# A change to a kernel

A Trainium2 kernel in raw Bass. Each change is traced through the code before it is run; then its result is given, and at the end why.

## The inputs

From the reference program:

~~~python
D_MODEL = 1024
BATCH = 1
SEQ = 1024
DEPTH = 1
DEC_BATCH = 1
DEC_SEQ = 256
PAST_LEN = 128
D_MIX = D_MODEL
HY_WIDTH = D_MIX // 2
HY_STREAMS = 3
SHORT_CONV = 3
FILT_BANDS = 16
FILT_EMB = 1 + 2 * FILT_BANDS
FILT_HIDDEN = 64
DECAY_TARGET = 1e-2
FAST_DECAY_PCT = 0.3
SLOW_DECAY_PCT = 1.5
N_HEADS = 8
QK_NOPE = 64
QK_ROPE = 32
QK_DIM = QK_NOPE + QK_ROPE
V_DIM = 64
MLA_WIDTH = N_HEADS * V_DIM
Q_LORA = 256
KV_LORA = 128
ROPE_THETA = 10000.0
Q_BLOCK = 128
D_FF = 4 * D_MODEL
PLE_DIM = 256
EPS = 1e-6
IN_COLS = HY_STREAMS * HY_WIDTH + Q_LORA + KV_LORA + QK_ROPE
kernel_name = "hymba_hyena_mla_encoder"
F32 = jnp.float32
~~~

The reference program's inputs, by name, type and shape:

~~~text
x_prompt: float32 [1, 1024, 1024]
x_sample: float32 [1, 256, 1024]
p_prompt: float32 [1, 1, 1024, 256]
p_sample: float32 [1, 1, 256, 256]
attn_norm_w: float32 [1, 1024]
w_in: float32 [1, 1024, 1952]
conv_w: float32 [1, 3, 1536]
conv_b: float32 [1, 1536]
filt_w1: float32 [1, 33, 64]
filt_b1: float32 [1, 64]
filt_freq: float32 [1, 64]
filt_w2: float32 [1, 64, 64]
filt_b2: float32 [1, 64]
filt_w3: float32 [1, 64, 1024]
filt_bias: float32 [1, 512]
q_a_norm_w: float32 [1, 256]
w_q_b: float32 [1, 256, 768]
kv_a_norm_w: float32 [1, 128]
w_kv_b: float32 [1, 128, 1024]
q_norm_w: float32 [1, 96]
k_norm_w: float32 [1, 96]
hy_out_norm_w: float32 [1, 512]
mla_out_norm_w: float32 [1, 512]
w_out: float32 [1, 1024, 1024]
mlp_norm_w: float32 [1, 1024]
w_mlp1: float32 [1, 1024, 4096]
w_mlp2: float32 [1, 4096, 1024]
w_ple_gate: float32 [1, 1024, 1024]
w_ple_proj: float32 [1, 256, 1024]
ple_norm_w: float32 [1, 1024]
~~~

## The kernel

This version passes the check below. Parts that the changes do not touch are left out, as marked.

~~~python
import math
from contextlib import ExitStack
import numpy as np
import concourse.bass as bass
from concourse import mybir
F32 = mybir.dt.float32
F32R = mybir.dt.float32r
ALU = mybir.AluOpType
ACT = mybir.ActivationFunctionType
AX = mybir.AxisListType
P = 128
D = 1024
LP, LS = 1024, 256
T = LP + LS
KD = D // P
HW = 512
CT = HW // P
NH, ROPE, QK = 8, 32, 96
EPS = 1e-6
BANK = 512
TOKENS = [(0, 512), (512, 512), (1024, 256)]
TZ = T + 1
SEG = [(0, 0, LP), (LP + 1, LP, LS)]
B_IN = 0
B_ATT = B_IN + 16
B_OUT = B_ATT + 9
# ... lines 27 to 42 left out
PARAMS = [("attn_norm", 8), ("mlp_norm", 8), ("ple_norm", 8), ("hy_norm", 4), ("mla_norm", 4),
          ("q_a", 2), ("kv_a", 1), ("conv", 48), ("filt_bias", 4), ("q_norm", 1), ("k_norm", 1),
          ("kr_norm", 1), ("filt_b1", 1), ("filt_freq", 1), ("filt_b2", 1), ("eps", 1)]
PCOL, _n = {}, 0
for _name, _w in PARAMS:
# ... lines 48 to 53 stand in the diff
class Steps:
    def __init__(self, eng, sem):
        self.eng, self.sem, self.start, self.count = eng, sem, 0, 0
# ... lines 57 to 61 left out
    def link(self, ins):
        self.did(ins)
        self.settle()
    def enter(self, i, per):
        self.before, self.per = self.start + self.count, per
# ... lines 67 to 70 left out
def build(nc, A, OUT):
    with ExitStack() as ctx:
        def sem(name):
            return ctx.enter_context(nc.semaphore(name))
# ... lines 75 to 77 left out
        def at(name, cols, offset, dt=F32, parts=P):
            assert offset % 32 == 0 and offset + 4 * cols <= SLAB - 32, (name, offset + 4 * cols)
            return nc.alloc_sbuf_tensor_at(name, [parts, cols], dt, offset=BASE + offset)
        TB, GB = 4 * T, 4 * BANK
        PRM, LSUM, NMAX, CON, RING = 0, 384, 704, 736, 1760
        R1 = RING + 6 * 4096
        R2 = R1 + 16 * TB
        ZB = -(-CT * 4 * TZ // 32) * 32
# ... lines 86 to 91 left out
        qms = at("qms", 20, R4 + 8 * TB + 224)
        mhalf = at("mhalf", 10, R4 + 8 * TB + 320)
        root = at("root", 20, R4 + 8 * TB)
        rinv = at("rinv", 20, R4 + 8 * TB + 96)
        gmax = at("gmax", 2, R4 + 8 * TB + 192)
        ones, ident = con[:, 0:P], con[:, P:2 * P]
        wst = [at(f"wst{s}", 1024, RING + 4096 * s) for s in range(2)]
        wh = [at(f"wh{s}", 1024, RING + 4096 * (2 + s), F32R) for s in range(2)]
        wl = [at(f"wl{s}", 1024, RING + 4096 * (4 + s), F32R) for s in range(2)]
        def tok(t, k):
            return t[:, k * T:(k + 1) * T]
        def par(name, k=0):
            return prm[:, PCOL[name] + k:PCOL[name] + k + 1]
        SMALL = R4 + 8 * TB
        msx, epsx, eps2x, epsq, rxi, kvv, kvf = [
            at(n, 10, SMALL + 384 + 64 * k)
            for k, n in enumerate(["msx", "epsx", "eps2x", "epsq", "rxi", "kvv", "kvf"])]
# ... lines 109 to 111 left out
        XL = at("XL", KD * T, R1 + KD * TB, F32R)
        feat = at("feat", T, R3, parts=66)
        farg = at("farg", T, R3 + TB)
# ... lines 115 to 123 stand in the diff
        rx = at("rx", T, R2)
        hraw = at("hraw", TZ + 2, R2 + 5120)
        x1c = at("x1c", TZ, R2 + 10272)
        x0c = at("x0c", CT * TZ, R2)
        zc = at("zc", CT * TZ, R2 + ZB)
# ... lines 129 to 132 left out
        tb = at("tb", 8 * BANK, R2 + ZB)
        tab = [at("tab0", 1024, R2 + 15424), at("tab1", 1024, R2 + ZB + 16384)]
        kfr = [at("kfr0", 3 * BANK, R3 + 2048), at("kfr1", 3 * BANK, R3 + 10240)]
        quad = at("quad", 2 * BANK, R3 + 16384)
        ct = at("ct", 5 * BANK, R2 + 5120)
        yt = at("yt", 4 * T, R2 + ZB)
        latk = at("latk", T, R3 + 2 * TB)
        latr = at("latr", T, R2 + 15392)
        latq = [at("latq0", T, R3), at("latq1", T, R1 + 8 * TB)]
        kvsq = at("kvsq", T, R3)
        kvdiag = at("kvdiag", T, R3 + TB)
        lqsq = [at(f"lqsq{s}", T, R1 + (10 + 2 * s) * TB) for s in range(2)]
        zg = [at(f"zg{k}", T, R1 + (7 + 2 * k) * TB) for k in range(CT)]
        xg = [at(f"xg{k}", T, R4 + [0, 1, 4, 5][k] * TB) for k in range(CT)]
        om = x0c
        kroped, krsq, tabq = [at(n, T, R3 + k * TB) for k, n in enumerate(["kroped", "krsq", "tabq"])]
# ... lines 149 to 171 left out
        vs0 = at("vs0", 10 * 256, R2 + ZB, F32R)
        vs_ = [vs0, vs]
        linv = at("linv", T, R1 + 15 * TB, parts=NH)
        dsq, dss, drc, dt = [at(n, T, R3 + k * TB) for k, n in enumerate(["dsq", "dss", "drc", "dt"])]
        X = at("X", KD * T, R4)
        xhl = at("xhl", 8 * T, R2, F32R)
        xh = [tok(xhl, k) for k in range(4)] + [tok(XH, k) for k in range(4)]
        xl = [tok(xhl, 4 + k) for k in range(4)] + [tok(XL, k) for k in range(4)]
        HH = [tok(XH, 4 + k) for k in range(4)]
        HL = [tok(XL, 4 + k) for k in range(4)]
        rest = at("rest", 16 * T, R1)
        rmix = [at("rhy", T, R2 + 7 * TB), at("rmla", T, R2 + 3 * TB)]
        pp = [tok(rest, 4 + k) for k in range(4)] + [tok(rest, 12 + k) for k in range(4)]
        pst = [drc, dss]
        ps = ctx.enter_context(nc.psum_tensor("ps", [P, 8 * BANK], F32))
        def acc(j):
            s = j % 2 * 3 * BANK
            return ps[:, s:s + T]
        def bank(k, n=BANK):
            return ps[:, k * BANK:k * BANK + n]
        def sub(t, k):
            return t[:, k * P:(k + 1) * P]
        prm_in, filt_in, decay_in = sem("prm_in"), sem("filt_in"), sem("decay_in")
        w_in0, w_in1 = sem("w_in0"), sem("w_in1")
        w_loaded = [w_in0, w_in1]
# ... lines 197 to 212 stand in the diff
            sem(n) for n in ("x_dead", "kv_sq", "kv_mm", "kv_var", "kvf_ready", "kv_sp", "lat_n")]
        lr_ready, lq_sq, lq_mm, epsq_ready = [sem(n) for n in ("lr_ready", "lq_sq", "lq_mm", "epsq_ready")]
        lat_hi, lat_lo, con2_in, ctab_in, gt_ready = [
# ... lines 216 to 220 left out
        qs_mm, qs_ev, rinv_ready, half_ready = [sem(n) for n in ("qs_mm", "qs_ev", "rinv_ready", "half_ready")]
# ... lines 222 to 259 left out
        def _(sp):
# ... lines 261 to 263 left out
            def load_next(b, slot):
                sp.wait_ge(w_lo, b - 1)
                load_block(b, slot)
            def load_att(b):
                sp.wait_ge(w_lo, b - 1)
                sp.dma_start(wst[b % 2][:, 0:BANK], A["wb"][b][:, 0:BANK]).then_inc(w_loaded[b % 2], 16)
# ... lines 270 to 278 left out
            def store_z(c):
                sp.wait_ge(z_mul, c + 1)
                for q, o, n in SEG:
                    sp.dma_start(A["zs"][c][:, o:o + n], zc[:, c * TZ + q:c * TZ + q + n]).then_inc(zs_out, 16)
            def store_x0(c):
                sp.wait_ge(conv_done, 9 + c)
                for q, o, n in SEG:
                    sp.dma_start(A["xs"][c][:, o:o + n], x1c[:, q:q + n]).then_inc(x0_out, 16)
# ... lines 287 to 289 left out
                sp.dma_start(tab[n % 2][:, :], A["tab"][ORDER[n]]).then_inc(tab_in[n % 2], 16)
            def load_kf(n):
                if n >= 2:
# ... lines 293 to 298 stand in the diff
            load_block(B_IN, 0)
# ... lines 300 to 312 stand in the diff
            load_next(B_IN + 5, 1)
            sp.wait_ge(filt_mm, 22)
            load_ktab(0)
            load_ktab(1)
            load_tab(0)
            load_next(B_IN + 6, 0)
            load_next(B_IN + 7, 1)
            load_next(B_IN + 8, 0)
# ... lines 321 to 323 left out
            load_next(B_IN + 9, 1)
# ... lines 325 to 327 left out
            load_next(B_IN + 10, 0)
# ... lines 329 to 334 left out
            load_next(B_IN + 11, 1)
            store_z(3)
            load_next(B_IN + 12, 0)
# ... lines 338 to 375 left out
            for c in range(CT):
                sp.wait_ge(hz_ready, c + 1)
                sp.dma_start(A["hz"][c], tok(yt, c)).then_inc(hz_out, 16)
# ... lines 379 to 381 left out
            for k in range(CT):
                for q, o, n in SEG:
                    sp.dma_start(zc[:, k * TZ + q:k * TZ + q + n], A["hz"][k][:, o:o + n]).then_inc(hz_in[k], 16)
# ... lines 385 to 388 left out
            for k in range(KD):
                sp.dma_start(tok(X, k), tok(A["xT"], k)).then_inc(xr_in[k], 16)
# ... lines 391 to 394 left out
            for k in range(2):
                sp.dma_start(pst[k][:, :], tok(A["pT"], k)).then_inc(pst_in, 16)
# ... lines 397 to 406 left out
        def _(act):
            fn = nc.scalar.activation
            def split(b, free=None, landed=None):
                act.wait_ge(w_loaded[b % 2], 16 * (b // 2 + 1) if landed is None else landed)
                if free is not None:
                    act.wait_ge(*free)
                fn(wh[b % 2][:, :], wst[b % 2][:, :], ACT.Copy).then_inc(w_hi, 1)
            def split_in(i, per, b, free):
                split(b, free, i * (8 * per) + 16 * (b // 2 + 1))
            def split_att(b, free=None):
                act.wait_ge(w_loaded[b % 2], 16 * (b // 2 + 1))
                if free is not None:
                    act.wait_ge(*free)
                fn(wh[b % 2][:, 0:BANK], wst[b % 2][:, 0:BANK], ACT.Copy).then_inc(w_hi, 1)
# ... lines 421 to 433 stand in the diff
                if u == 0 and c:
                    act.wait_ge(z_mul, c)
                if i == 8:
                    act.wait_ge(z_mul, CT)
                if i > 8:
                    act.wait_ge(x0_out, 32 * c)
                fn(conv_out(i), hraw[:, 1:1 + TZ], ACT.Identity, bias=tap(i, 3), scale=tap(i, 1)).then_inc(h_lin, 1)
# ... lines 441 to 448 left out
            def inverse_out(u):
# ... lines 450 to 452 left out
                for h in range(2):
                    ins = fn(kb(YMAP[2 * g + h])[:, 256 * half:256 * half + 256].rearrange("p (c b) -> p c b", c=2),
                             src[:, :, h, :], ACT.Copy)
# ... lines 456 to 479 stand in the diff
            split_at(6)
            middle_tap(4)
            spectrum_out(0)
# ... lines 483 to 512 left out
            fn(kvsq[:, :], acc(J_IN + 12), ACT.Square).then_inc(kv_sq, 1)
            act.wait_ge(acc_free, J_IN + 12)
            fn(latk[:, :], acc(J_IN + 12), ACT.Identity, scale=par("kv_a")).then_inc(acc_free, 1)
# ... lines 516 to 518 left out
            fn(latr[:, :], acc(J_IN + 13), ACT.Copy).then_inc(acc_free, 1)
# ... lines 520 to 523 left out
            fn(tok(LH, 2), latk[:, :], ACT.Copy).then_inc(lat_hi, 1)
            for k in range(2):
                act.wait_ge(mm_done, J_IN + 15 + k)
                act.wait_ge(x_dead, 6)
                fn(tok(LH, k), acc(J_IN + 14 + k), ACT.Identity, scale=par("q_a", k)).then_inc(lat_hi, 1)
                fn(lqsq[k][:, :], acc(J_IN + 14 + k), ACT.Square).then_inc(lq_sq, 1)
                fn(latq[k][:, :], acc(J_IN + 14 + k), ACT.Identity, scale=par("q_a", k)).then_inc(acc_free, 1)
            split_att(B_ATT + 1, (mm_done, J_IN + 16))
            def key_parts(pair):
# ... lines 533 to 535 left out
                fn(ksq[pair][:, :], acc(J_K + pair), ACT.Square).then_inc(k_sq, 1)
# ... lines 537 to 540 left out
                for q, o, n in SEG:
                    ins = fn(om[:, pair * TZ + q:pair * TZ + q + n], acc(J_K + pair)[:, o:o + n], ACT.Identity,
                             scale=par("k_norm"))
                ins.then_inc(acc_free, 1)
            act.wait_ge(lr_ready, 1)
            fn(krsq[:, :], latr[:, :], ACT.Square).then_inc(kr_t, 1)
# ... lines 547 to 549 left out
            fn(kroot[:, :], acc(J_K + 4)[:, 0:80], ACT.Sqrt, bias=par("eps"), scale=1.0 / QK).then_inc(k_rt, 1)
# ... lines 551 to 558 left out
            fn(kinv, acc(J_K + 5)[0:NH, :], ACT.Copy).then_inc(kinv_ready, 1)
# ... lines 560 to 566 left out
            def query_square(j, i):
# ... lines 568 to 571 left out
                fn(qsq[:, o:o + n], bank(7, n), ACT.Square).then_inc(c_sq, 1)
# ... lines 573 to 597 left out
            def exponentials(n):
# ... lines 599 to 605 left out
                fn(ex[n % 2][:, 0:w], ps[:, n % 2 * 1024:n % 2 * 1024 + w], ACT.Exp,
                   bias=nmax[:, n % 2:n % 2 + 1], scale=rinv[:, h % 2 * 10 + t:h % 2 * 10 + t + 1],
                   accum_out=lsum[:, t * NH + h:t * NH + h + 1]).then_inc(s_exp, 1)
# ... lines 609 to 644 left out
            def side_root(q, n):
                act.wait_ge(side_mm, 3 * q + 1)
                fn(root[:, 0:10], bank(6)[:, 0:10], ACT.Sqrt, bias=par("eps"), scale=1.0 / n).then_inc(n_rt, 1)
# ... lines 648 to 670 left out
            def x_part(k, scale=None):
                if scale is None:
                    fn(xh[k], tok(X, k), ACT.Copy).then_inc(n_hi, 1)
                else:
                    fn(xh[k], tok(X, k), ACT.Identity, scale=scale).then_inc(n_hi, 1)
            for m in range(KD):
# ... lines 677 to 686 left out
                fn(dsq[:, :], tok(X, m), ACT.Square).then_inc(n_sq, 1)
# ... lines 688 to 692 left out
            def hidden(j, js, b, f, done, landed):
# ... lines 694 to 700 left out
                fn(dsq[:, :], acc(js + f), ACT.Relu).then_inc(acc_free, 1)
                act.wait_ge(h_v, done + 1)
                fn(HH[f], dt[:, :], ACT.Square).then_inc(h_hi, 1)
# ... lines 704 to 729 left out
            for m in range(KD):
# ... lines 731 to 734 left out
                fn(dsq[:, :], acc(J_PLE + m), ACT.Square).then_inc(pp_sq, 1)
                act.wait_ge(acc_free, J_PLE + m)
                fn(pp[m], acc(J_PLE + m), ACT.Copy).then_inc(acc_free, 1)
                if m in (3, 7):
                    split(B_GATE + m // 4, (mm_done, J_PLE + m + 1))
            for k in range(6, 8):
                x_part(k)
            for m in range(KD):
                j = J_GATE + m
                if m == 0:
                    side_root(3, D)
# ... lines 746 to 751 left out
                fn(dsq[:, :], acc(j), ACT.Sigmoid).then_inc(acc_free, 1)
                if m < 6:
                    split(B_GATE + 2 + m, (mm_done, j + 1))
        @block.gpsimd
        def _(pool):
            G = nc.gpsimd
            def split(b, cols=1024):
# ... lines 759 to 799 stand in the diff
            G.tensor_tensor(tok(LL, 2), latk[:, :], tok(LH, 2).bitcast(F32), ALU.subtract).then_inc(lat_lo, 1)
            for k in range(2):
                pool.wait_ge(acc_free, J_IN + 15 + k)
                pool.wait_ge(lat_hi, k + 2)
                G.tensor_tensor(tok(LL, k), latq[k][:, :], tok(LH, k).bitcast(F32), ALU.subtract).then_inc(lat_lo, 1)
            split(B_ATT + 1, BANK)
            for c in range(CT):
                pool.wait_ge(gt_ready, c + 1)
                pool.wait_ge(xg_in[c], 16)
                G.tensor_tensor(tok(yt, c), tok(yt, c), xg[c][:, :], ALU.mult).then_inc(hz_ready, 1)
                if c == 1:
                    split(B_ATT + 2, BANK)
            def operand_lo(j, i):
# ... lines 813 to 815 left out
                G.tensor_tensor(lo[j % 2][:, o:o + n], cfc[i % 2][:, 0:n], hi[j % 2][:, o:o + n].bitcast(F32),
                                ALU.subtract).then_inc(c_lo, 1)
            for j in range(NH):
# ... lines 819 to 821 left out
                if j == 0:
                    pool.wait_ge(half_ready, 1)
                if j >= 2:
                    pool.wait_ge(s_exp, 10 * (j - 1))
                G.tensor_tensor(rinv[:, j % 2 * 10:j % 2 * 10 + 10], qms[:, j % 2 * 10:j % 2 * 10 + 10],
                                mhalf[:, :], ALU.pow).then_inc(rinv_ready, 1)
# ... lines 828 to 830 left out
        def _(dve):
            V = nc.vector
            st = Steps(dve, dve_step)
            def split(b, slot):
                dve.wait_ge(w_hi, b + 1)
                V.tensor_tensor(wl[slot][:, :], wst[slot][:, :], wh[slot][:, :].bitcast(F32),
                                ALU.subtract).then_inc(w_lo, 1)
            def split_att(b):
                dve.wait_ge(w_hi, b + 1)
                V.tensor_tensor(wl[b % 2][:, 0:BANK], wst[b % 2][:, 0:BANK], wh[b % 2][:, 0:BANK].bitcast(F32),
                                ALU.subtract).then_inc(w_lo, 1)
            def diagonal(d, col=0):
                st.settle()
                st.link(V.reciprocal(rinv[:, col:col + 10], root[:, col:col + 10]))
                for t in range(10):
                    scale(sub(d, t), ident, rinv[:, col + t:col + t + 1])
                tell(diag_ready)
            def tell(s):
                st.settle()
                dve.sem_inc(s, 1)
            def tt(o, a, b, op):
                st.did(V.tensor_tensor(o, a, b, op))
            def axpy(o, c, a, b, op=ALU.add):
                st.did(V.scalar_tensor_tensor(o, a, c, b, ALU.mult, op))
            def scale(o, a, c):
                st.did(V.tensor_scalar(o, a, c, None, ALU.mult))
            def tiles(t, k):
                return t[:, k * BANK:(k + 1) * BANK]
            V.memset(mhalf[:, :], -0.5).then_inc(half_ready, 1)
# ... lines 860 to 868 stand in the diff
                dve.wait_ge(x_hi, k + 1)
# ... lines 870 to 885 stand in the diff
                dve.wait_ge(filt_mm, t + 3)
                V.tensor_tensor(kb(t), bank(6 + t % 2), kb(t), ALU.mult).then_inc(kern_ev, 1)
            def normed(i):
                dve.wait_ge(mm_done, J_IN + i + 1)
                if i:
                    dve.wait_ge(conv_done, i)
                for c, o, n in SEG:
                    tt(hraw[:, 1 + c:1 + c + n], acc(J_IN + i)[:, o:o + n], rx[:, o:o + n], ALU.mult)
                tell(acc_free)
            def left_tap(i):
                dve.wait_ge(h_lin, i + 1)
                st.link(V.scalar_tensor_tensor(conv_out(i), hraw[:, 0:TZ], tap(i, 0), conv_out(i), ALU.mult, ALU.add))
            def right_tap(i):
                V.scalar_tensor_tensor(conv_out(i), hraw[:, 2:2 + TZ], tap(i, 2), conv_out(i), ALU.mult, ALU.add
# ... lines 900 to 907 stand in the diff
                st.settle()
                tt(kb(12, 16), lo, hi, S_)
                st.settle()
# ... lines 911 to 918 left out
            def even_end(a, b):
# ... lines 920 to 927 left out
                tell(y_ready)
# ... lines 929 to 952 left out
            def odd_real(d0, t):
# ... lines 954 to 969 left out
                tell(y_ready)
# ... lines 971 to 979 left out
            def kernel_sample():
# ... lines 981 to 983 left out
                st.settle()
                tt(kb(18), t_(ta, 4), t_(ta, 5), A)
                tt(kb(19), t_(ta, 4), t_(ta, 5), S_)
# ... lines 987 to 1017 stand in the diff
            def spread_out(dst, factor):
                tt(dst[:, :].rearrange("p (t j) -> p t j", t=10), ident.unsqueeze(1).broadcast_to([P, 10, P]),
                   factor[:, :].unsqueeze(2).broadcast_to([P, 10, P]), ALU.mult)
                tell(diag_ready)
            dve.wait_ge(rxi_ready, 1)
            spread_out(xdiag, rxi)
            dve.wait_ge(rx_sp, 1)
            st.did(V.tensor_copy(rx[:, 0:1024], ps[:, 6 * BANK:8 * BANK]))
            tell(rx_taken)
            dve.wait_ge(rx_sp, 2)
# ... lines 1028 to 1033 stand in the diff
            kernel_tile(2)
            right_tap(0)
# ... lines 1036 to 1050 stand in the diff
            right_tap(2)
            folded()
            conv(3)
            kernel_sample()
# ... lines 1055 to 1070 left out
            st.did(V.tensor_copy(kb(16, 18), t_(zT, 8, 10)))
            tt(kb(18), t_(zT, 8), t_(zT, 9), A)
            tt(kb(19), t_(zT, 8), t_(zT, 9), S_)
# ... lines 1074 to 1084 stand in the diff
                g = ORDER[n]
                dve.wait_ge(kf_in[n % 2], 32 * (n // 2 + 1))
                dve.wait_ge(zf_mm, u + 1)
                z = bank(6 + u % 2).rearrange("p (h c) -> p h c", h=2)
                k = kfr[n % 2][:, :].rearrange("p (h c) -> p h c", h=3)
                cols = slice(256 * half, 256 * half + 256)
                q = [quad[:, 256 * m:256 * m + 256] for m in range(4)]
                tt(quad[:, 0:BANK].rearrange("p (h c) -> p h c", h=2), z, k[:, 0:2, cols], ALU.mult)
                tt(quad[:, BANK:2 * BANK].rearrange("p (h c) -> p h c", h=2), z, k[:, 1:3, cols], ALU.mult)
                pr, pi = kb(YMAP[2 * g])[:, cols], kb(YMAP[2 * g + 1])[:, cols]
                st.settle(but=1)
                tt(pr, q[0], q[1], S_)
                st.settle(but=1)
                tt(pi, q[2], q[3], A)
                if g < 2:
                    st.settle()
                    st.did(V.tensor_copy(pr[0:1, :], q[0][0:1, :]))
                    st.did(V.tensor_copy(pi[0:1, :], q[1][0:1, :]))
                tell(p_ready)
# ... lines 1104 to 1183 left out
            def outputs():
# ... lines 1185 to 1195 left out
                tt(out_tile(9), cb(R_(6)), cb(w[19]), S_)
                tell(hy_done)
            product(0)
# ... lines 1199 to 1205 stand in the diff
            product(11)
            left_tap(11)
            product(12)
            product(13)
            right_tap(11)
            product(14)
            product(15)
            even_sums()
            product(16)
            product(17)
            even_folds()
# ... lines 1217 to 1222 stand in the diff
            tell(kv_var)
# ... lines 1224 to 1229 stand in the diff
            outputs()
            dve.wait_ge(kv_sp, 2)
            V.tensor_tensor(latk[:, 1024:T], latk[:, 1024:T], bank(6, 256), ALU.mult).then_inc(lat_n, 1)
            dve.wait_ge(lr_ready, 1)
            dve.wait_ge(ctab_in, 32)
            V.scalar_tensor_tensor(crot[:, :], latr[:, :], par("kr_norm"), ctab[:, :], ALU.mult, ALU.mult
                                   ).then_inc(kr_t, 1)
            for k in range(CT):
                dve.wait_ge(zg_in[k], 16)
                axpy(tok(yt, k), par("filt_bias", k), zg[k][:, :], tok(yt, k))
                tell(gt_ready)
            dve.wait_ge(lq_mm, 1)
            V.scalar_tensor_tensor(epsq[:, :], bank(6, 10), EPS / 256, eps2x[:, :], ALU.mult, ALU.add
                                   ).then_inc(epsq_ready, 1)
            dve.wait_ge(lat_lo, 3)
            scale(tabq[:, :], ctab2[:, :], par("q_norm"))
            dve.wait_ge(kr_u, 1)
            V.tensor_tensor(kroped[64:96, :], crot[64:96, :], cshift[64:96, :], ALU.add).then_inc(kr_s, 1)
# ... lines 1248 to 1254 left out
            def query(j, i):
# ... lines 1256 to 1259 left out
                V.tensor_tensor(cfc[i % 2][:, 0:n], bank(7, n), tabq[:, o:o + n], ALU.mult).then_inc(c_f, 1)
            def query_sums(j):
                dve.wait_ge(qs_mm, j + 1)
                V.scalar_tensor_tensor(qms[:, j % 2 * 10:j % 2 * 10 + 10], bank(7, 10), 1.0 / QK, epsq[:, :],
                                       ALU.mult, ALU.add).then_inc(qs_ev, 1)
            def key(j, i):
# ... lines 1266 to 1273 left out
                V.tensor_tensor(dst[64:128, 0:n], kroped[64:128, o:o + n], ps[64:128, 7 * BANK:7 * BANK + n],
                                ALU.mult).then_inc(c_f, 1)
            def value_lo(p, i):
# ... lines 1277 to 1279 left out
                V.tensor_tensor(v5[:, ta:tb, :, 1, :], bank(7, n).rearrange("p (t h c) -> p t h c", t=tb - ta, h=2),
                                v5[:, ta:tb, :, 0, :].bitcast(F32), ALU.subtract).then_inc(v_lo, 1)
# ... lines 1282 to 1295 left out
            def output(g):
# ... lines 1297 to 1299 left out
                V.tensor_tensor(om[64 * (h % 2):64 * (h % 2) + 64, c:c + 256],
                                bank(6, 256)[0:64, :], oc[:, :], ALU.add).then_inc(o_ev, 1)
# ... lines 1302 to 1318 left out
            for n in range(80):
                h, t, g, u = n // 10, n % 10, n // 2, n % 2
                for k, kt, kn_ in halves(n):
                    dve.wait_ge(t_hi, k + 1)
                    q = (slice(None), slice(kt, kt + kn_), slice(u * P, (u + 1) * P))
                    V.tensor_tensor(ptl[g % 2][:, :].rearrange("p (k q) -> p k q", k=8)[q],
                                    bank(4 + k % 2, kn_ * P).rearrange("p (k q) -> p k q", k=kn_),
                                    pth[g % 2][:, :].rearrange("p (k q) -> p k q", k=8)[q].bitcast(F32),
                                    ALU.subtract).then_inc(t_lo, 1)
# ... lines 1328 to 1356 left out
            def mixer_add(n, src):
# ... lines 1358 to 1360 left out
                V.tensor_tensor(dss[:, :], dss[:, :], src[:, :], ALU.add).then_inc(mix_add, 1)
# ... lines 1362 to 1368 left out
            def residual(m, half, product=dt):
                j = W_OUT[half][m]
                dve.wait_ge(mm_done, j + 1)
                V.tensor_tensor(product[:, 0:T], acc(j), rmix[half][:, :], ALU.mult).then_inc(acc_free, 1)
                dve.wait_ge(acc_free, j + 1)
                V.tensor_tensor(tok(X, m), tok(X, m), product[:, 0:T], ALU.add).then_inc(res_ready, 1)
# ... lines 1375 to 1410 left out
            def x_part(k, scale=None):
                n = KD + X_ORDER.index(k) + 1 if scale is not None else 2 * KD + k + 1
                dve.wait_ge(n_hi, n)
                if scale is None:
                    V.tensor_tensor(xl[k], tok(X, k), xh[k].bitcast(F32), ALU.subtract).then_inc(n_lo, 1)
# ... lines 1416 to 1418 left out
            def add_square(m, ready):
# ... lines 1420 to 1422 left out
                else:
                    dve.wait_ge(n_sum, m)
                    V.tensor_tensor(dss[:, :], dss[:, :], dsq[:, :], ALU.add).then_inc(n_sum, 1)
# ... lines 1426 to 1446 left out
            def hidden(j, b, slot, f, done):
                dve.wait_ge(acc_free, j + (f + 1))
                V.tensor_tensor(dt[:, :], dsq[:, :], dss[:, :], ALU.mult).then_inc(h_v, 1)
# ... lines 1450 to 1452 left out
                V.tensor_tensor(HL[f], drc[:, :], HH[f].bitcast(F32), ALU.subtract).then_inc(h_lo, 1)
                split(b, slot)
                dve.wait_ge(h_lo, done + 1)
            def output_tile(j, js, m):
                dve.wait_ge(mm_done, j + (m + 1))
                V.tensor_tensor(tok(X, m), tok(X, m), acc(js + m), ALU.add).then_inc(acc_free, 1)
# ... lines 1459 to 1498 left out
            for m in range(KD):
# ... lines 1500 to 1504 left out
                V.tensor_tensor(dt[:, :], dt[:, :], dsq[:, :], ALU.mult).then_inc(sig_used, 1)
                dve.wait_ge(sig_used, m + 1)
                V.tensor_tensor(tok(X, m), tok(X, m), dt[:, :], ALU.add).then_inc(y_done, 1)
# ... lines 1508 to 1510 left out
        def _(pe):
            mm = nc.tensor.matmul
            def passes(out, terms, first=True, last=True):
                n = len(terms)
                for k, ((ah, al), (bh, bl)) in enumerate(terms):
                    mm(out, ah, bh, start=first and k == 0, stop=False)
                    mm(out, ah, bl, start=False, stop=False)
                    ins = mm(out, al, bh, start=False, stop=last and k == n - 1)
                return ins
            def weights_ready(b):
                pe.wait_ge(w_lo, b + 1)
# ... lines 1522 to 1524 left out
            def linear(j, jslot, slot, subs, xs, waits=(), first=True, last=True, aside={}, dead=None):
                if first:
                    slot_ready(j)
                for k, (s, (xh, xl)) in enumerate(zip(subs, xs)):
                    if waits:
                        pe.wait_ge(*waits[k])
                    for a, b in ((wh, xh), (wh, xl), (wl, xh)):
                        for o, n in TOKENS:
                            ins = mm(acc(jslot)[:, o:o + n], sub(a[slot], s), b[:, o:o + n],
                                     start=(first and k == 0 and a is wh and b is xh),
                                     stop=(last and k == len(subs) - 1 and a is wl))
# ... lines 1536 to 1538 left out
                        ins.then_inc(dead, 1)
                    for step in aside.get(k, ()):
                        step()
# ... lines 1542 to 1560 stand in the diff
                else:
                    for n in range(2):
                        ins = mm(bank(6 + n), ones, d[:, n * BANK:(n + 1) * BANK], start=True, stop=True)
                ins.then_inc(done, 1)
            def x_spread(piece):
                if piece:
                    pe.wait_ge(rx_taken, 1)
                else:
                    pe.wait_ge(diag_ready, 1)
                spread_rows(xdiag, piece, rx_sp)
            def kernel_tile(t):
                back, half = t >= 8 and t < 16 or t >= 18, t // 10
                if t >= 2:
                    pe.wait_ge(kern_ev, t - 1)
# ... lines 1575 to 1580 stand in the diff
            def kernel_group(n):
                g = ORDER[n]
                pe.wait_ge(ktab_in[n % 2], 16 * (n // 2 + 1))
# ... lines 1584 to 1586 left out
                for h in range(2):
                    for k in range(2):
                        ins = mm(bank(6 + h), sub(ktab[n % 2], 2 * h + k), kb(YMAP[2 * g + k]),
                                 start=(k == 0), stop=(k == 1))
                ins.then_inc(spec_mm, 1)
            def z_turn(t):
                col = t * P + (t >= 8)
                if t == 0:
                    pe.wait_ge(z_mul, CT)
# ... lines 1596 to 1598 left out
                for c in range(CT):
                    ins = nc.tensor.transpose(bank(6 + t % 2)[:, c * P:(c + 1) * P],
                                              zc[:, c * TZ + col:c * TZ + col + P], ident)
# ... lines 1602 to 1614 left out
            def z_inverse(u):
# ... lines 1616 to 1618 left out
                for c in range(2):
                    for h in range(2):
                        o = 256 * half + P * c
                        ins = mm(bank(6 + u % 2)[:, 256 * c:256 * c + 256], kb(YMAP[2 * g + h])[:, o:o + P],
# ... lines 1623 to 1631 left out
            def kv_sums():
                pe.wait_ge(kv_sq, 1)
                pe.wait_ge(inv_ev, 20)
                for t in range(10):
                    ins = mm(bank(6)[:, t:t + 1], sub(kvsq, t), ones[:, 0:1], start=True, stop=True)
# ... lines 1637 to 1641 left out
                    pe.wait_ge(diag_ready, 2)
                spread_rows(kvdiag, piece, kv_sp)
            xs = [(tok(XH, k), tok(XL, k)) for k in range(KD)]
# ... lines 1645 to 1662 stand in the diff
                if k == 7:
                    kernel_tile(0)
            def two_tiles(k):
                kernel_tile(2 * k + 1)
                kernel_tile(2 * k + 2)
            def last_tiles(k):
                if k < 3:
                    kernel_tile(17 + k)
# ... lines 1671 to 1679 left out
            def turns(k):
                for t in {4: (0, 1, 2), 5: (3, 4, 5), 6: (6, 7), 7: (8, 9)}.get(k, ()):
                    z_turn(t)
# ... lines 1683 to 1974 left out
    return feat, np.ascontiguousarray(decay, dtype=np.float32)
# ... lines 1976 to 2023 left out
def parameters(p):
# ... lines 2025 to 2036 left out
    put("k_norm", np.concatenate([k[:64], k[:64]])[:, None])
    kr = np.concatenate([k[64:], k[64:][SWAP]])
    put("kr_norm", np.concatenate([kr, kr])[:, None])
    for name, src in (("filt_b1", "filt_b1"), ("filt_freq", "filt_freq"), ("filt_b2", "filt_b2")):
        put(name, np.concatenate([p[src], p[src]])[:, None])
    out[:, PCOL["eps"]] = EPS
    return out
def twice(w):
    out = np.zeros((2 * w.shape[0], 2 * w.shape[1]), np.float32)
    out[:w.shape[0], :w.shape[1]] = out[w.shape[0]:, w.shape[1]:] = w
    return out
def feature_major(a, b):
    x = np.concatenate([a, b], 0).T
    return np.ascontiguousarray(x.reshape(-1, P, T).transpose(1, 0, 2).reshape(P, -1))
def kernel(**inputs):
# ... lines 2052 to 2054 left out
    one = {k: v[0] for k, v in p.items()}
    feat, decay = filter_constants()
    tabq, tabk = rotary_tables()
    con, con2 = selections()
    arrays = {
        "xT": feature_major(one["x_prompt"], one["x_sample"]),
# ... lines 2061 to 2066 stand in the diff
        "w3": np.concatenate([one["filt_w3"], one["filt_w3"]]), "tab": fft_tables(),
    }
    nc = bacc.Bacc("TRN2", target_bir_lowering=False, num_devices=1)
    aps = {k: nc.dram_tensor(k, v.shape, F32, kind="ExternalInput").ap()
# ... lines 2071 to 2077 left out
    y = np.asarray(y).reshape(P, KD, T).transpose(2, 1, 0).reshape(T, D)
    return np.ascontiguousarray(y[:LP])[None], np.ascontiguousarray(y[LP:])[None]
~~~

## The check

Each version is built for the chip and then run in the instruction-level simulator with its race detector on. The run must end, and the outputs must be finite and agree with the reference within bounds. A version can fail by a data race, a semaphore race, a deadlock, NaN or inf, wrong values, a read of memory that it has not written, or a refusal by the build. The simulator fills memory that was never written with NaN and refuses most reads of bytes that still belong to an earlier tile. The race detector takes semaphore waits and drains, with what follows from them, as order. Queue order serves between TensorE's matmuls and transposes, except in the row-tile case below; on another engine it does not order a compute instruction's write after an earlier compute instruction's read, whatever the distance. It also counts as data races, when nothing orders them, two engines on one PSUM bank and 32-partition quadrant, reads included; two matmuls from different row tiles of one tiling mode into one bank and quadrant; and two Pool instructions in which different Q7 cores both read or both write the same 16 partitions, the cores being counted from each operand's start partition. A wait on an engine's compute instruction covers its earlier compute instructions. Most reads of SBUF or PSUM bytes last written under another tensor's name are refused, padding included.

## Change 1, to the kernel above

~~~diff
--- before.py
+++ after.py
@@ -48,6 +48,7 @@
     PCOL[_name] = _n
     _n += _w
 NPARAM = _n
+TURN = float(np.nextafter(np.float32(2 * math.pi), np.float32(0)))
 GROUPS = 10
 ORDER = [1, 9, 0, 5, 3, 7, 2, 8, 4, 6]
 YMAP = [2, 3, 18, 19, 8, 12, 0, 1, 10, 14, 4, 5, 11, 15, 6, 7, 9, 13, 16, 17]
@@ -115,9 +116,10 @@
         frnd = at("frnd", T, R3 + 2 * TB)
         fhid = at("fhid", T, R3 + 3 * TB)
         xraw = at("xraw", KD * T, R4)
-        xsq = [at(f"xsq{s}", T, R2 + ZB + s * TB) for s in range(2)]
-        xss = at("xss", T, R2 + ZB + 2 * TB)
-        xdiag = xsq[0]
+        xt = [at("xt0", D, R2 + ZB + TB), at("xt1", D, R2 + ZB + TB + 4096), at("xt2", D, R2 + 15424)]
+        xdiag = at("xdiag", T, R2 + ZB)
+        xsum = at("xsum", 10, R2 + ZB + 13312)
+        fturn = at("fturn", 3, R2 + ZB + 13376)
         fw1 = at("fw1", P, R2 + ZB + 15360, parts=66)
         fw2 = at("fw2", P, R2 + ZB + 15872)
         fw3 = at("fw3", 1024, R2 + ZB + 16384)
@@ -197,16 +199,19 @@
         w_hi, w_lo = sem("w_hi"), sem("w_lo")
         mm_done, acc_free = sem("mm_done"), sem("acc_free")
         dve_step = sem("dve_step")
-        filt_mm, filt_arg, filt_sin, w23_in = sem("filt_mm"), sem("filt_arg"), sem("filt_sin"), sem("w23_in")
+        filt_mm, filt_arg, filt_sin = sem("filt_mm"), sem("filt_arg"), sem("filt_sin")
+        w2_in, w3_in = sem("w2_in"), sem("w3_in")
         kern_ev, y_ready, spec_mm, spec_ev = sem("kern_ev"), sem("y_ready"), sem("spec_mm"), sem("spec_ev")
         ktab_in = [sem("ktab_in0"), sem("ktab_in1")]
         tab_in = [sem("tab_in0"), sem("tab_in1")]
         kf_in = [sem("kf_in0"), sem("kf_in1")]
         kst_out, zs_out, x0_out = sem("kst_out"), sem("zs_out"), sem("x0_out")
         x_in = [sem(f"x_in{k}") for k in range(KD)]
-        x_sq, x_sum, x_hi, x_lo = sem("x_sq"), sem("x_sum"), sem("x_hi"), sem("x_lo")
-        rx_mm, ms_ready, rxi_ready, rx_sp, rx_taken = [
-            sem(n) for n in ("rx_mm", "ms_ready", "rxi_ready", "rx_sp", "rx_taken")]
+        x_hi, x_lo, x_sum = sem("x_hi"), sem("x_lo"), sem("x_sum")
+        xt_in = [sem(f"xt_in{s}") for s in range(3)]
+        ms_ready, rxi_ready, rx_sp, rx_taken = [
+            sem(n) for n in ("ms_ready", "rxi_ready", "rx_sp", "rx_taken")]
+        turn_ready, filt_lin = sem("turn_ready"), sem("filt_lin")
         h_lin, conv_done, z_mul, zt_mm, zt_ev = [sem(n) for n in ("h_lin", "conv_done", "z_mul", "zt_mm", "zt_ev")]
         zf_mm, p_ready, inv_mm, inv_ev, hy_done = [sem(n) for n in ("zf_mm", "p_ready", "inv_mm", "inv_ev", "hy_done")]
         x_dead, kv_sq, kv_mm, kv_var, kvf_ready, kv_sp, lat_n = [
@@ -293,6 +298,10 @@
                     sp.wait_ge(p_ready, 2 * n - 2)
                 sp.dma_start(kfr[n % 2][:, 0:1024], A["kf"][ORDER[n]]).then_inc(kf_in[n % 2], 16)
                 sp.dma_start(kfr[n % 2][:, 1024:1536], A["kf"][ORDER[n]][:, 0:BANK]).then_inc(kf_in[n % 2], 16)
+            def load_tokens(t):
+                if t >= 3:
+                    sp.wait_ge(x_sum, t - 2)
+                sp.dma_start(xt[t % 3][:, :], A["xt"][t]).then_inc(xt_in[t % 3], 16)
             sp.dma_start(feat[:, :], A["feat"]).then_inc(filt_in, 16)
             sp.dma_start(fw1[:, :], A["w1"]).then_inc(filt_in, 16)
             sp.dma_start(prm[:, :], A["prm"]).then_inc(prm_in, 16)
@@ -300,13 +309,16 @@
             sp.dma_start(con[:, :], A["con"]).then_inc(prm_in, 16)
             for k in range(KD):
                 sp.dma_start(tok(xraw, k), tok(A["xT"], k)).then_inc(x_in[k], 16)
-            sp.dma_start(fw2[:, :], A["w2"]).then_inc(w23_in, 16)
+            sp.dma_start(fw2[:, :], A["w2"]).then_inc(w2_in, 16)
             load_block(B_IN + 1, 1)
-            sp.dma_start(fw3[:, :], A["w3"]).then_inc(w23_in, 16)
+            for t in range(3):
+                load_tokens(t)
+            sp.dma_start(fw3[:, :], A["w3"]).then_inc(w3_in, 16)
+            for t in range(3, 10):
+                load_tokens(t)
             load_next(B_IN + 2, 0)
             load_next(B_IN + 3, 1)
             sp.wait_ge(x_lo, KD)
-            sp.wait_ge(x_sq, KD)
             for q in range(4):
                 sp.dma_start(kb(5 * q, 5 * q + 5), A["decay"][:, 5 * q * BANK:5 * (q + 1) * BANK]).then_inc(decay_in, 16)
             load_next(B_IN + 4, 0)
@@ -421,13 +433,18 @@
             def x_hi_part(k):
                 act.wait_ge(x_in[k], 16)
                 fn(tok(XH, k), tok(xraw, k), ACT.Identity, scale=par("attn_norm", k)).then_inc(x_hi, 1)
-            def x_square(k):
-                if k >= 2:
-                    act.wait_ge(x_sum, max(1, k - 2))
-                fn(xsq[k % 2][:, :], tok(xraw, k), ACT.Square).then_inc(x_sq, 1)
+            def token_sums(t):
+                act.wait_ge(xt_in[t % 3], 16 * (t // 3 + 1))
+                fn(xt[t % 3][:, :], xt[t % 3][:, :], ACT.Square, accum_out=xsum[:, t:t + 1]).then_inc(x_sum, 1)
+            def filter_turns(layer):
+                act.wait_ge(filt_mm, layer + 1)
+                if layer == 0:
+                    act.wait_ge(turn_ready, 1)
+                fn(farg[:, :], acc(1), ACT.Identity, bias=fturn[:, 1 + layer:2 + layer], scale=fturn[:, 0:1]
+                   ).then_inc(filt_lin, 1)
             def filter_sine(layer):
                 act.wait_ge(filt_arg, layer + 1)
-                fn(fhid[:, :], farg[:, :], ACT.Sin).then_inc(filt_sin, 1)
+                fn(fhid[:, :], frnd[:, :], ACT.Sin, scale=-TURN).then_inc(filt_sin, 1)
             def middle_tap(i):
                 act.wait_ge(acc_free, J_IN + i + 1)
                 c, u = part(i)
@@ -456,24 +473,27 @@
                 ins.then_inc(inv_ev, 1)
             def split_at(i):
                 split(B_IN + i, (mm_done, J_IN + i - 1))
+            act.wait_ge(half_ready, 1)
+            fn(gmax[:, 0:1], mhalf[:, 0:1], ACT.Sin)
+            split(B_IN)
             act.wait_ge(prm_in, 32)
-            split(B_IN)
-            for k in range(3):
+            x_hi_part(0)
+            x_hi_part(1)
+            filter_turns(0)
+            for k in range(2, 5):
                 x_hi_part(k)
-            x_square(0)
-            x_hi_part(3)
-            x_square(1)
-            x_hi_part(4)
             filter_sine(0)
             x_hi_part(5)
-            x_square(2)
+            split(B_IN + 1)
             x_hi_part(6)
-            x_square(3)
+            token_sums(0)
+            filter_turns(1)
             x_hi_part(7)
-            split(B_IN + 1)
-            for k in range(4, KD):
-                x_square(k)
+            for t in range(1, 5):
+                token_sums(t)
             filter_sine(1)
+            for t in range(5, 10):
+                token_sums(t)
             for i in range(1, 5):
                 split_at(i + 1)
                 middle_tap(i - 1)
@@ -759,41 +779,14 @@
                 pool.wait_ge(w_hi, b + 1)
                 G.tensor_tensor(wl[b % 2][:, 0:cols], wst[b % 2][:, 0:cols], wh[b % 2][:, 0:cols].bitcast(F32),
                                 ALU.subtract).then_inc(w_lo, 1)
-            def square_sum(k):
-                pool.wait_ge(x_sq, k + 1)
-                if k > 1:
-                    pool.wait_ge(x_sum, k - 1)
-                a = xsq[0] if k == 1 else xss
-                G.tensor_tensor(xss[:, :], a[:, :], xsq[k % 2][:, :], ALU.add).then_inc(x_sum, 1)
-            def gate_z(c):
-                pool.wait_ge(conv_done, 2 * c + 2)
-                z = zc[:, c * TZ:(c + 1) * TZ]
-                G.tensor_tensor(z, z, x1c[:, :], ALU.mult).then_inc(z_mul, 1)
-            for k in range(1, KD):
-                square_sum(k)
             pool.wait_ge(half_ready, 1)
             pool.wait_ge(ms_ready, 1)
             G.tensor_tensor(rxi[:, :], msx[:, :], mhalf[:, :], ALU.pow).then_inc(rxi_ready, 1)
-            pool.wait_ge(w_lo, 2)
-            split(B_IN + 2)
-            split(B_IN + 3)
-            gate_z(0)
-            split(B_IN + 4)
-            split(B_IN + 5)
-            gate_z(1)
-            split(B_IN + 6)
-            split(B_IN + 7)
-            gate_z(2)
-            split(B_IN + 8)
-            split(B_IN + 9)
-            gate_z(3)
-            for b in range(B_IN + 10, B_IN + 15):
-                split(b)
             pool.wait_ge(kv_var, 1)
             G.tensor_tensor(kvf[:, :], kvv[:, :], mhalf[:, :], ALU.pow).then_inc(kvf_ready, 1)
-            split(B_IN + 15)
             pool.wait_ge(acc_free, J_IN + 14)
             G.tensor_tensor(latr[:, :], latr[:, :], rx[:, :], ALU.mult).then_inc(lr_ready, 1)
+            pool.wait_ge(w_lo, B_ATT)
             split(B_ATT, BANK)
             pool.wait_ge(lat_hi, 1)
             pool.wait_ge(x_dead, 6)
@@ -860,9 +853,6 @@
             for col in (0, LP + 1, TZ + 1):
                 st.did(V.memset(hraw[:, col:col + 1], 0.0))
             ROUND = 1.5 * 2.0 ** 23
-            C1 = 6.28125
-            C2 = float(np.float32(2 * math.pi - C1))
-            PI = float(np.nextafter(np.float32(math.pi), np.float32(0)))
             C = [1.0, math.cos(math.pi / 8), math.cos(math.pi / 4), math.cos(3 * math.pi / 8)]
             A, S_ = ALU.add, ALU.subtract
             def x_low(k):
@@ -870,16 +860,19 @@
                 V.scalar_tensor_tensor(tok(XL, k), tok(xraw, k), par("attn_norm", k), tok(XH, k).bitcast(F32),
                                        ALU.mult, ALU.subtract).then_inc(x_lo, 1)
             def argument(layer):
-                dve.wait_ge(filt_mm, layer + 1)
-                st.link(V.tensor_scalar(farg[:, :], acc(1), par("filt_b1" if layer == 0 else "filt_b2"),
-                                        par("filt_freq"), ALU.add, ALU.mult))
-            def turns():
-                st.link(V.tensor_scalar(frnd[:, :], farg[:, :], 1 / (2 * math.pi), ROUND, ALU.mult, ALU.add))
-                st.link(V.tensor_scalar(frnd[:, :], frnd[:, :], ROUND, None, ALU.subtract))
-            def reduced(c):
-                st.link(V.scalar_tensor_tensor(farg[:, :], frnd[:, :], -c, farg[:, :], ALU.mult, ALU.add))
-            def bounded():
-                V.tensor_scalar(farg[:, :], farg[:, :], PI, -PI, ALU.min, ALU.max).then_inc(filt_arg, 1)
+                dve.wait_ge(filt_lin, layer + 1)
+                if layer:
+                    dve.wait_ge(filt_sin, 1)
+                st.link(V.tensor_scalar(frnd[:, :], farg[:, :], ROUND, None, ALU.add))
+                V.scalar_tensor_tensor(frnd[:, :], frnd[:, :], ROUND, farg[:, :], ALU.subtract, ALU.subtract
+                                       ).then_inc(filt_arg, 1)
+            def gate_z(c):
+                dve.wait_ge(conv_done, 2 * c + 2)
+                z = zc[:, c * TZ:(c + 1) * TZ]
+                V.tensor_tensor(z, z, x1c[:, :], ALU.mult).then_inc(z_mul, 1)
+            def lows(i):
+                if i >= 2:
+                    split(B_IN + i, i % 2)
             def kernel_tile(t):
                 if t % 5 == 0:
                     dve.wait_ge(decay_in, 16 * 4)
@@ -900,8 +893,11 @@
                                        ).then_inc(conv_done, 1)
             def conv(i):
                 normed(i)
+                lows(i + 2)
                 left_tap(i)
                 right_tap(i)
+                if i in (3, 5, 7):
+                    gate_z(i // 2)
             def t_(t, n, m=None):
                 return t[:, n * BANK:(n + 1 if m is None else m) * BANK]
             def even_start(lo, hi):
@@ -987,31 +983,23 @@
                 tell(y_ready)
             def kernel_odd(a):
                 return t_(ta, a) if a < 4 else kb(4 + a)
-            dve.wait_ge(w_hi, 1)
-            V.tensor_tensor(wl[0][:, :], wst[0][:, :], wh[0][:, :].bitcast(F32), ALU.subtract).then_inc(w_lo, 1)
             dve.wait_ge(prm_in, 32)
+            st.link(V.tensor_scalar(fturn[:, 0:1], par("filt_freq"), 1 / (2 * math.pi), None, ALU.mult))
+            tt(fturn[:, 1:2], fturn[:, 0:1], par("filt_b1"), ALU.mult)
+            tt(fturn[:, 2:3], fturn[:, 0:1], par("filt_b2"), ALU.mult)
+            tell(turn_ready)
+            split(B_IN, 0)
             x_low(0)
             x_low(1)
             argument(0)
-            x_low(2)
-            turns()
-            x_low(3)
-            reduced(C1)
-            x_low(4)
-            reduced(C2)
-            bounded()
-            x_low(5)
+            for k in range(2, 6):
+                x_low(k)
+            split(B_IN + 1, 1)
             x_low(6)
             x_low(7)
-            dve.wait_ge(w_hi, 2)
-            V.tensor_tensor(wl[1][:, :], wst[1][:, :], wh[1][:, :].bitcast(F32), ALU.subtract).then_inc(w_lo, 1)
             argument(1)
-            turns()
-            reduced(C1)
-            reduced(C2)
-            bounded()
-            dve.wait_ge(rx_mm, 1)
-            st.link(V.tensor_scalar(msx[:, :], bank(6, 10), 1.0 / D, EPS, ALU.mult, ALU.add))
+            dve.wait_ge(x_sum, 10)
+            st.link(V.tensor_scalar(msx[:, :], xsum[:, :], 1.0 / D, EPS, ALU.mult, ALU.add))
             dve.sem_inc(ms_ready, 1)
             st.did(V.tensor_scalar(epsx[:, :], msx[:, :], EPS, None, ALU.mult))
             st.did(V.tensor_scalar(eps2x[:, :], msx[:, :], EPS * EPS, None, ALU.mult))
@@ -1028,6 +1016,7 @@
             st.did(V.tensor_copy(rx[:, 1024:T], bank(6, 256)))
             tell(rx_taken)
             normed(0)
+            lows(2)
             kernel_tile(0)
             left_tap(0)
             kernel_tile(1)
@@ -1036,15 +1025,20 @@
             for t in range(3, 7):
                 kernel_tile(t)
             normed(1)
+            lows(3)
             kernel_tile(7)
             kernel_tile(8)
             left_tap(1)
             kernel_tile(9)
             kernel_tile(10)
             right_tap(1)
-            for t in range(11, 17):
+            kernel_tile(11)
+            kernel_tile(12)
+            gate_z(0)
+            for t in range(13, 17):
                 kernel_tile(t)
             normed(2)
+            lows(4)
             for t in range(17, 20):
                 kernel_tile(t)
             left_tap(2)
@@ -1074,11 +1068,13 @@
             tell(y_ready)
             even_start(t_(zT, 0, 4), t_(zT, 4, 8))
             normed(9)
+            lows(11)
             even_end(t_(tb, 0), t_(tb, 7))
             left_tap(9)
             right_tap(9)
             odd_imag(turned(4), tb)
             normed(10)
+            lows(12)
             odd_real(turned(0), tb)
             def product(u):
                 n, half = u // 2, u % 2
@@ -1199,7 +1195,10 @@
             product(1)
             left_tap(10)
             right_tap(10)
-            for u in range(2, 10):
+            for u in range(2, 6):
+                product(u)
+            lows(13)
+            for u in range(6, 10):
                 product(u)
             normed(11)
             product(10)
@@ -1217,6 +1216,7 @@
             product(18)
             product(19)
             even_parts()
+            lows(14)
             odd_sums()
             dve.wait_ge(kv_mm, 1)
             st.did(V.scalar_tensor_tensor(kvv[:, :], bank(6, 10), 1.0 / P, epsx[:, :], ALU.mult, ALU.add))
@@ -1224,6 +1224,7 @@
             odd_folds()
             dve.wait_ge(kvf_ready, 1)
             spread_out(kvdiag, kvf)
+            lows(15)
             odd_parts()
             dve.wait_ge(kv_sp, 1)
             V.tensor_tensor(latk[:, 0:1024], latk[:, 0:1024], ps[:, 6 * BANK:8 * BANK], ALU.mult).then_inc(lat_n, 1)
@@ -1542,19 +1543,13 @@
             def filter_layer(layer):
                 w, x = [(fw1, feat), (fw2, fhid)][layer]
                 if layer:
-                    pe.wait_ge(w23_in, 32)
+                    pe.wait_ge(w2_in, 16)
                     pe.wait_ge(filt_sin, 1)
                 else:
                     pe.wait_ge(filt_in, 32)
                 for o, n in TOKENS:
                     ins = mm(acc(1)[:, o:o + n], w[:, :], x[:, o:o + n], start=True, stop=True)
                 ins.then_inc(filt_mm, 1)
-            def x_sums():
-                pe.wait_ge(x_sum, KD - 1)
-                pe.wait_ge(prm_in, 32)
-                for t in range(10):
-                    ins = mm(bank(6)[:, t:t + 1], sub(xss, t), ones[:, 0:1], start=True, stop=True)
-                ins.then_inc(rx_mm, 1)
             def spread_rows(d, piece, done):
                 if piece:
                     ins = mm(bank(6, LS), ones, d[:, 2 * BANK:T], start=True, stop=True)
@@ -1575,6 +1570,7 @@
                 else:
                     pe.wait_ge(rx_taken, 2)
                     pe.wait_ge(filt_sin, 2)
+                    pe.wait_ge(w3_in, 16)
                 rows = slice(64 * half, 64 * half + 64)
                 mm(bank(6 + t % 2), fhid[rows, (t % 10) * P:(t % 10 + 1) * P],
                    fw3[rows, BANK * back:BANK * back + BANK], start=True, stop=True).then_inc(filt_mm, 1)
@@ -1645,18 +1641,16 @@
             def block(i, aside, waits=(), dead=None):
                 weights_ready(B_IN + i)
                 if i == 1:
-                    pe.wait_ge(filt_arg, 2)
+                    pe.wait_ge(filt_lin, 2)
                 linear(J_IN + i, J_IN + i, (B_IN + i) % 2, range(KD), xs, waits, dead=dead,
                        aside={k: [lambda k=k: aside(k)] for k in range(KD)})
             def nothing(k):
                 pass
             def second_layer(k):
-                if k == 5:
+                if k == 2:
                     filter_layer(1)
             def x_norm(k):
-                if k == 1:
-                    x_sums()
-                if k == 4:
+                if k == 5:
                     x_spread(0)
                 if k == 6:
                     x_spread(1)
@@ -2061,6 +2055,7 @@
         "pT": feature_major(one["p_prompt"][0], one["p_sample"][0]),
         "wb": weight_blocks(one["w_in"], one["w_q_b"], one["w_kv_b"], one["w_out"], one["w_mlp1"],
                             one["w_mlp2"], one["w_ple_gate"], one["w_ple_proj"]),
+        "xt": np.concatenate([one["x_prompt"], one["x_sample"]], 0).reshape(10, P, D),
         "prm": parameters(one), "con": con, "con2": con2, "tabq": tabq, "tabk": tabk,
         "feat": feat, "decay": decay,
         "w1": twice(one["filt_w1"]), "w2": twice(one["filt_w2"]),
~~~

### Trace

1. Hunks in order.
- `TURN`: the float32 just below float32(2π).
- Buffers: `xsq`, `xss` go; `xt0..2`, `xdiag`, `xsum`, `fturn` come, in R2.
- Semaphores: `w23_in` becomes `w2_in`, `w3_in`; `x_sq`, `rx_mm` go; `xt_in[3]`, `turn_ready`, `filt_lin` come.
- SP: `load_tokens`, new order, no `x_sq` wait.
- ScalarE: `token_sums`, `filter_turns`, a negative Sin scale, a dummy Sin into `gmax`, a new opening order.
- Pool: square sums, `gate_z` and the low splits 2..15 go; a wait `w_lo >= 16` comes.
- VectorE: shorter range reduction, `gate_z`, `lows(2..15)`, `fturn`, `msx` from `xsum`.
- TensorE: `x_sums` goes, layer 1 moves to k==2, `x_spread(0)` to k==5, `filt_lin` guards block 1, `w3_in` guards kernel tile 0.
- Host: array `xt`.

2. Space. TB=5120 and ZB=20512. From R2+ZB: `xdiag` 0..5120, `xt0` 5120..9216, `xt1` 9216..13312, `xsum` 13312..13352, `fturn` 13376..13388, `fw1` 15360. `xt2` is R2+15424..19520, above `x1c` (ends 15396) and below ZB. These are disjoint. All offsets divide by 32.

3. Reuse of those bytes. `zc[0]` ends at 5124, four bytes into `xt0`; `zc[1]` covers 5124..10248; `zc[2]` ends at 15372, over `xsum` and `fturn`. Can a tap write them too early? Any `middle_tap` waits `acc_free >= J_IN+1`, told by `normed(0)`, which follows `wait_ge(x_sum, 10)` and both `rx_sp` waits. So the token sums, the reads of `xsum` and the reads of `xdiag` are finished. `tab0` lies on `xt2`: SP waits `filt_mm >= 22`, and kernel tile 0 waited `rx_taken >= 2`, again after x_sum 10. That closes too.

4. Token ring. t=0,1,2 load with no wait. t=3 waits x_sum 1, so slot 0 is used up; t=6 waits 4; t=9 waits 7. `token_sums` waits 16, 32, 48, 64 on slot 0 at t=0,3,6,9. Only one DMA per slot is in flight, so the counts are unambiguous; the Trainium skill's DMA page warns of exactly the shared case, and one semaphore per slot avoids it. Square in place, with `accum_out` into a separate column, is a legal SBUF operation.

5. Values of the sums. `xt` is (10,128,1024), token on the partition, so `xsum[p,t]` is the raw square sum of token 128t+p. The removed matmul put the same layout in bank 6. `msx` scales by 1/D as before.

6. Range reduction. f = acc·(freq/2π) + b·freq/2π. `frnd = f+ROUND`, then (frnd−ROUND)−f = −r with |r| ≤ 0.5. Sin of −TURN·(−r) = TURN·r, at most 3.1415925, under π. The sign is right. The rounding error stays of the order of the argument times fp32 epsilon, as with the old argument.

7. Hazards of the filter. `farg` layer 1 is written by ScalarE after `filter_sine(0)` waited filt_arg 1, so VectorE has read layer 0. `frnd` layer 1 waits `filt_sin >= 1`. `fhid` layer 1 follows filt_mm 2. acc(1), banks 3-5: layer 1's matmul waits filt_sin 1, later than `filter_turns(0)` on ScalarE. Block 1 waits `filt_lin >= 2`. Meanwhile block 0 uses banks 0-2. No conflict.

8. `fturn`: column 0 is linked before columns 1 and 2 read it; `tell(turn_ready)` settles all three, and ScalarE waits it. `prm_in >= 32` precedes.

9. Dummy Sin: reads `mhalf` after `half_ready`; writes `gmax`, outside `xraw` (which ends at R4+8TB). Its later writer is left out, but by its place among the attention statistics it comes after many waits on ScalarE.

10. Opening deadlock? ScalarE: split 0, x_hi 0,1, filter_turns(0) (needs feat, fw1, turn_ready). VectorE tells turn_ready before waiting w_hi 1. filter_sine(0) needs filt_arg 1, which needs w_hi 1, x_hi 2 and filt_lin 1, all issued before it. filter_turns(1) needs TensorE at block 0, k==2: x_lo 3, from x_hi 3, already issued, plus w2_in. x_hi 7 follows, then x_lo 8. SP's x_sum 7 comes from sums 0..6: loads 3..6 feed them. Every wait is met. `fw3` has its own semaphore, waited before kernel tile 0.

11. Decay load: the removed x_sq wait guarded a read of `xraw` that no longer exists; x_lo 8 covers x_low and, through x_hi, the high parts.

12. `rx` chain: VectorE waits x_sum 10, Pool computes pow, `diag_ready` 1, block 1 k==5 spreads into banks 6-7, VectorE copies, k==6 waits rx_taken 1, k==7 tile 0 waits rx_taken 2. Closed.

13. Low splits on VectorE. `lows(2)` waits w_hi 3; ScalarE's `split_at(2)` waited mm_done 1, so block 0 no longer reads wl[0]. SP load 2 needs w_lo 1. Block 2 needs w_lo 3, issued before kernel tile 1 is wanted there. `lows(3)` follows normed(1), before tiles 7..16; the tiles 3..6 before it are in block 2, already allowed. `lows(4)` follows normed(2) (mm_done 3), and `split_at(4)` follows middle_tap(1), whose acc_free 2 is told. Load 5 needs w_lo 4, then SP waits filt_mm 22: tiles 17..19 are in block 3, which needs w_lo 4. Tile 19 needs kern_ev 18, from tile 17 after lows(4), whose load 4 is earlier in SP's queue. No cycle.

14. Middle and last trips. conv(3)..conv(8) give lows 5..10, then 11, 12, 13, 14, 15: each b once, in order. `lows(i+2)` needs mm_done i+1, which `normed(i)` already waited. For 13 it needs block 11, which needs acc_free 10 from normed(9). lows(14) comes after product 19; lows(15) after kvf, as Pool's split 15 did. Where the spectral matmuls stand among blocks 12..14, and some SP waits, is left out; not decided here.

15. gate_z: (0) after right_tap(1), (1..3) in conv(3,5,7). It waits conv_done 2c+2, its own engine's semaphore. `middle_tap` for u==0 waits z_mul c; for c=1 the gate is already before normed(2), so it cannot lock. For i==8 z_mul 4 is told in conv(7).

16. Pool: `w_lo >= 16` precedes its increment to 17, so increments by two engines stay ordered. ATT load needs w_lo 15, which frees slot 0.

17. Weighing: no fault is found in the printed lines. The riskiest new accesses are the low splits inline in VectorE's queue, closed early by `split_at` and SP's order, with some residue in hidden placements; and acc(1), closed by `pe.wait_ge(filt_lin, 2)`. The forecast is a pass, with a late deadlock as the chief alternative.

Verdict before the run: it passes the check (chance of passing: 83 in 100).

### Result

The version passed the check. It also gave the right result on a Trainium2 chip.

## Why change 1 passed

A near version failed with a semaphore race:

~~~text
SemaphoreRace: PE (I-4768) waits for semaphore $113 w23_in >= 16, which can be met by SP (I-181) (incremented it to 16) and also by SP (I-186) (incremented it to 32): on hardware the wait may pass after either.
~~~

From that version to this one:

~~~diff
--- before.py
+++ after.py
@@ -200,5 +200,6 @@
         mm_done, acc_free = sem("mm_done"), sem("acc_free")
         dve_step = sem("dve_step")
-        filt_mm, filt_arg, filt_sin, w23_in = sem("filt_mm"), sem("filt_arg"), sem("filt_sin"), sem("w23_in")
+        filt_mm, filt_arg, filt_sin = sem("filt_mm"), sem("filt_arg"), sem("filt_sin")
+        w2_in, w3_in = sem("w2_in"), sem("w3_in")
         kern_ev, y_ready, spec_mm, spec_ev = sem("kern_ev"), sem("y_ready"), sem("spec_mm"), sem("spec_ev")
         ktab_in = [sem("ktab_in0"), sem("ktab_in1")]
@@ -309,9 +310,9 @@
             for k in range(KD):
                 sp.dma_start(tok(xraw, k), tok(A["xT"], k)).then_inc(x_in[k], 16)
-            sp.dma_start(fw2[:, :], A["w2"]).then_inc(w23_in, 16)
+            sp.dma_start(fw2[:, :], A["w2"]).then_inc(w2_in, 16)
             load_block(B_IN + 1, 1)
             for t in range(3):
                 load_tokens(t)
-            sp.dma_start(fw3[:, :], A["w3"]).then_inc(w23_in, 16)
+            sp.dma_start(fw3[:, :], A["w3"]).then_inc(w3_in, 16)
             for t in range(3, 10):
                 load_tokens(t)
@@ -1195,8 +1196,10 @@
             left_tap(10)
             right_tap(10)
-            for u in range(2, 10):
+            for u in range(2, 6):
+                product(u)
+            lows(13)
+            for u in range(6, 10):
                 product(u)
             normed(11)
-            lows(13)
             product(10)
             product(11)
@@ -1541,5 +1544,5 @@
                 w, x = [(fw1, feat), (fw2, fhid)][layer]
                 if layer:
-                    pe.wait_ge(w23_in, 16)
+                    pe.wait_ge(w2_in, 16)
                     pe.wait_ge(filt_sin, 1)
                 else:
@@ -1568,5 +1571,5 @@
                     pe.wait_ge(rx_taken, 2)
                     pe.wait_ge(filt_sin, 2)
-                    pe.wait_ge(w23_in, 32)
+                    pe.wait_ge(w3_in, 16)
                 rows = slice(64 * half, 64 * half + 64)
                 mm(bank(6 + t % 2), fhid[rows, (t % 10) * P:(t % 10 + 1) * P],
~~~

The easiest place to break is the filter weights. Before the change both loads incremented `w23_in`, and one wait, `pe.wait_ge(w23_in, 32)`, took both. That total is unambiguous.

Layer 1 now runs in block 0 at k==2, and `fw3` is issued after three token loads, so the second layer should wait for `fw2` alone. The near version did this with `w23_in >= 16` on the shared semaphore. The message says that the wait can be met by SP (I-181), to 16, or SP (I-186), to 32. These are likely the `fw2` and `fw3` loads.

Nothing holds the `fw3` load until that wait has passed, and nothing orders its increment after the `fw2` load's. The Trainium skill's DMA page states the chip-side rule: engines finish independently, so two DMAs in flight on one semaphore can fill 16 between them before either has fully landed.

In this version `pe.wait_ge(w2_in, 16)` can be met only by `fw2`, and `pe.wait_ge(w3_in, 16)` before kernel tile 0 only by `fw3`. The token ring is safe in the same way: `xt_in[t % 3]` has one load in flight, because reloads wait `x_sum`.

The near diff also moves `lows(13)` ahead of `product(6)`; the message does not concern it.

The trace in hindsight. The forecast was right.

Step 10 touches the deciding place, "`fw3` has its own semaphore", and lists `w2_in` among the waits. It does not say that a count of 16 on one shared semaphore would be ambiguous; step 4 states that rule, but for the token slots only.

The recounts hold: ring waits 1, 4, 7 and 16 to 64; `zc[2]` ending at 15372; TURN/2 about 3.1415925; `lows(13)` behind block 11, which needs the tenth `acc_free`.

Step 14 left the later spectral placements and SP waits open, and step 9 placed the later writer of `gmax` by a guess. The pass settles both for the simulator; the chip run gave the right result too.

To carry over. When a wait for the sum of two DMA loads is split into an earlier wait for the first alone, check whether the second load's increment is ordered after that wait or after the first load's increment; if it is ordered after neither, give each load its own semaphore.
